# A change to a kernel

A Trainium2 kernel in raw Bass. Each change is traced through the code before it is run; then its result is given, and at the end why.

## The inputs

From the reference program:

~~~python
D_MODEL = 2048
BATCH = 1
SEQ = 512
DEPTH = 1
HEAD_DIM = 128
HEADS_PER_GROUP = 4
DILATED_GROUPS = ((128, 1), (512, 4), (2048, 16))
N_ATTN_HEADS = HEADS_PER_GROUP * len(DILATED_GROUPS)
ATTN_WIDTH = N_ATTN_HEADS * HEAD_DIM
ATTN_OUT_WIDTH = HEADS_PER_GROUP * HEAD_DIM
ATTN_BLOCK = 128
ROPE_THETA = 10000.0
CONV_CHANNELS = D_MODEL // 2
CONV_WIDTH = 31
N_BRANCHES = 2
IN_SPLITS = [ATTN_WIDTH, 2 * ATTN_WIDTH, 3 * ATTN_WIDTH, 3 * ATTN_WIDTH + 2 * CONV_CHANNELS]
IN_COLS = 3 * ATTN_WIDTH + 2 * CONV_CHANNELS + N_BRANCHES * D_MODEL
PEER_HEADS = 8
PEER_N_KEYS = 128
PEER_N_EXPERTS = PEER_N_KEYS * PEER_N_KEYS
PEER_QUERY_DIM = 256
PEER_HALF = PEER_QUERY_DIM // 2
PEER_TOPK = 16
PEER_CHUNK = 128
NORM_EPS = 1e-6
MASK_VALUE = -1e30
kernel_name = 'hybrid_dilated_conformer_peer_block'
_drawn_inputs = setup_inputs
def setup_inputs(seed: int = 0) -> dict:
    key = jax.random.key(seed)
    ks = jax.random.split(key, 20)
    f32 = jnp.float32
    D = D_MODEL
    nrm = lambda k, shape, scale: jax.random.normal(k, shape, f32) * scale
    return {
        'x': nrm(ks[0], (BATCH, SEQ, D), 1.0),
        'c': nrm(ks[1], (BATCH, D), 1.0),
        'positions': (jnp.arange(SEQ, dtype=jnp.int32)[None, :]
                      + jax.random.randint(ks[2], (BATCH, 1), 0, 4096, dtype=jnp.int32)),
        'ada_w': nrm(ks[3], (DEPTH, D, 6 * D), 0.5 * D ** -0.5),
        'ada_b': nrm(ks[4], (DEPTH, 6 * D), 0.01),
        'norm_gains': 1.0 + nrm(ks[5], (DEPTH, 4, D), 0.05),
        'w_in': nrm(ks[6], (DEPTH, D, IN_COLS), D ** -0.5),
        'w_attn_o': nrm(ks[7], (DEPTH, ATTN_OUT_WIDTH, D), ATTN_OUT_WIDTH ** -0.5),
        'conv_w': nrm(ks[8], (DEPTH, CONV_WIDTH, 1, CONV_CHANNELS), CONV_WIDTH ** -0.5),
        'conv_b': nrm(ks[9], (DEPTH, CONV_CHANNELS), 0.01),
        'conv_ln_g': 1.0 + nrm(ks[10], (DEPTH, CONV_CHANNELS), 0.05),
        'conv_ln_b': nrm(ks[11], (DEPTH, CONV_CHANNELS), 0.01),
        'w_conv_o': nrm(ks[12], (DEPTH, CONV_CHANNELS, D), CONV_CHANNELS ** -0.5),
        'w_out': nrm(ks[13], (DEPTH, D, D), D ** -0.5),
        'peer_w_q': nrm(ks[14], (DEPTH, D, PEER_HEADS * PEER_QUERY_DIM), D ** -0.5),
        'peer_sub_keys': nrm(ks[15], (DEPTH, PEER_HEADS, 2, PEER_N_KEYS, PEER_HALF), PEER_HALF ** -0.5),
        'peer_down': nrm(ks[16], (DEPTH, PEER_N_EXPERTS, D), D ** -0.5),
        'peer_up': nrm(ks[17], (DEPTH, PEER_N_EXPERTS, D), (PEER_HEADS * PEER_TOPK) ** -0.5),
    }
def setup_inputs(seed=0):
    import zlib
    import numpy as np
    out = dict(_drawn_inputs(seed))
    spreads = {}
    factors = {'conv_ln_b': 3.607}
    for name, (base, spread) in spreads.items():
        noise = np.random.default_rng([zlib.crc32(name.encode()), seed]).standard_normal(out[name].shape)
        drawn = base * np.exp(spread * noise) if base else spread * noise
        out[name] = __import__('jax').numpy.asarray(drawn.astype(out[name].dtype))
    for name, factor in factors.items():
        out[name] = (out[name] * factor).astype(out[name].dtype)
    return out
~~~

## The kernel

This version passes the check below. Parts that the changes do not touch are left out, as marked.

~~~python
import concourse.bass as bass
from concourse import mybir
from contextlib import ExitStack
import itertools
D = 2048
S = 512
P = 128
DH = 128
HG = 4
NG = 3
DILATIONS = (1, 4, 16)
AW = NG * HG * DH
CC = D // 2
CW = 31
CO = CC // P
PH = 8
TK = 16
KT = D // P
TT = S // P
NT = 512
EPS = 1e-6
SCALE = float(DH) ** -0.5
MASK = -1e30
LOWEST = -3.4028235e38
GLU0 = 3 * AW
# ... lines 26 to 32 stand in the diff
UP_LAG = 22
WIDE = 208
END = BLOCKS + 64
C_ID = 0
C_ONE = C_ID + P
C_SEL = C_ONE + P
C_INV = C_SEL + P
C_SGN = C_INV + 1
C_EPS = C_SGN + 1
C_IOTA = C_EPS + 1
C_M0 = C_IOTA + TK
C_M1 = C_M0 + TT * 2 * P
C_M2 = C_M1 + P
C_END = C_M2 + P
S_C = 0
S_ADAB = S_C + KT
S_GAIN = S_ADAB + 6 * KT
S_CB = S_GAIN + 4 * KT
S_LG = S_CB + CO
# ... lines 52 to 76 left out
                v += 4
            else:
                a += 4
    return done, act, dve
DONE, ATOOK, VTOOK = tail_counts()
def chunk_ends():
    out, plain = [], 0
    for c in range(len(STAGES)):
        for kind, i, k in tail_groups(c):
            for _ in range(k - 1):
                plain += 1
                out.append((False, plain))
            if k:
                out.append((True, DONE[c, kind, i] + 4))
    return out
ENDS = chunk_ends()
LAST = len(STAGES) - 1
TAIL_END = DONE[LAST, "sc", 3] + 4
# ... lines 95 to 102 stand in the diff
    assert len(out) == len(ENDS) - ALONE
    return out
def reached(chunks):
    return PACE[chunks - 1 - ALONE] if chunks > ALONE else 0
PACE = block_pace()
def slot_table(count, *spans):
    table, fills, last = [], {}, {}
    for b in range(count):
        at, slots = max(span for span in spans if span[0] <= b)
        s = (b - at) % slots
        table.append((s, fills.get(s, 0), last.get(s)))
        fills[s] = fills.get(s, 0) + 1
        last[s] = b
    return table
# ... lines 117 to 124 stand in the diff
        on_dve |= {(5 + 3 * g, 2), (5 + 3 * g, 3), (6 + 3 * g, 0), (6 + 3 * g, 1), (6 + 3 * g, 2)}
    count, n = {}, [0, 0]
    for chunk in itertools.product(range(13), range(4)):
        n[chunk in on_dve] += 1
        count[chunk] = n[chunk in on_dve]
    return on_dve, count
LOW_ON_DVE, LOW_COUNT = low_counts()
EARLY = (3, 4, 7, 10)
class Steps:
    def __init__(self, eng, sem):
        self.eng, self.sem, self.n = eng, sem, 0
    def did(self, ins):
        ins.then_inc(self.sem, 1)
        self.n += 1
        return self.n
    def seen(self, value):
        self.eng.wait_ge(self.sem, value)
    def link(self, ins):
        self.seen(self.did(ins))
def block_kernel(nc, x, ada_w, w_in, w_attn_o, w_conv_o, w_out, w_q, down, up, keysT, pos, small, const, out):
# ... lines 145 to 152 left out
    with ctx:
        def sem(name):
            return ctx.enter_context(nc.semaphore(name))
        FRONT = 112
        front = ctx.enter_context(nc.sbuf_tensor("front", [P, FRONT * 256], fp32))
# ... lines 158 to 160 left out
        ps = psum[:, :].rearrange("p (b n) -> p b n", b=8)
        KB = 256
        def view(kb, *dims):
            size = 1
            for d in dims:
                size *= d
            where, start = (front, int(kb * KB)) if kb < FRONT else (back, int(kb * KB) - FRONT * KB)
            a = where[:, start:start + size]
            if len(dims) == 2:
                return a.rearrange("p (a b) -> p a b", a=dims[0])
            if len(dims) == 3:
                return a.rearrange("p (a b c) -> p a b c", a=dims[0], b=dims[1])
            return a
# ... lines 174 to 185 left out
        junk0 = view(32, D)
        xt = view(112, TT, D)
# ... lines 188 to 211 left out
        csil = view(201.5, KT)
# ... lines 213 to 219 left out
        conv_sum = [view(203.5 + 2 * b, S) for b in range(2)]
        stats = view(203.5, TT, NG, 2 * HG)
        coef = view(204, TT, NG, HG)
        stat_m = view(204.3, TT, HG)
        stat_d = view(204.5, TT, HG)
        ident = cst[:, C_ID:C_ID + P]
        ones = cst[:, C_ONE:C_ONE + P]
        same = cst[:, C_SEL:C_SEL + P]
        mask0 = cst[:, C_M0:C_M0 + TT * 2 * P].rearrange("p (b k) -> p b k", b=TT)
        mask1 = [None, cst[:, C_M1:C_M1 + P], cst[:, C_M2:C_M2 + P]]
        inv_freq = cst[:, C_INV:C_INV + 1]
        sgn = cst[:, C_SGN:C_SGN + 1]
        eps = cst[:, C_EPS:C_EPS + 1]
        iota = cst[:, C_IOTA:C_IOTA + TK]
        sc_w = sml[:, S_CW:S_CW + CO * CW].rearrange("p (c j) -> p c j", c=CO)
        gain = sml[:, S_GAIN:S_GAIN + 4 * KT].rearrange("p (g k) -> p g k", g=4)
        adab = sml[:, S_ADAB:S_ADAB + 6 * KT].rearrange("p (g k) -> p g k", g=6)
        tring = [view(kb, 4, NT) for kb in T_KB]
# ... lines 238 to 244 stand in the diff
        keys = [view(104, KT, P), view(169, KT, P)]
        sc = [view(kb, KT, P) for kb in (169, 144, 152, 144)]
        row = view(191, S - P)
        h2r = view(177, D)
        diag = view(24, 32, 32)
        g3r = view(28, NT)
        zs = view(30, NT)
        d_row = [view(kb, D) for kb in D_KB]
        u_row = [view(kb, D) for kb in U_KB]
        M = 193 + C_M0 / KB
        hot = view(M, 4 * TK, TK)
        idx4 = view(M + 4, 2, P).bitcast(u32)
        cand = view(202.5, 2, TK * TK)
        gate4 = view(204.5, 2, P)
        gate = view(205.5, PH, TK)
        v12 = view(206, HG, TK)
        i12 = view(206.25, HG, TK).bitcast(u32)
        i12f = view(206.5, HG, TK)
        picked = view(206.75, 2, 2, TK)
        pair = view(207, 2, 2, TK).bitcast(u32)
        pairf = view(207.25, 2 * 2 * TK)
        top = view(207.5, 2, TK)
        topi = view(207.625, 2, TK).bitcast(u32)
        den = view(202.4, 2)
        rden = view(202.42, 2)
        zq = view(202.44, 4)
        pre = view(202.1, 2, TK)
        gel = view(202.225, 2, TK)
        actv = view(201.5, 2, TK)
        scr_o = nc.dram_tensor("attn_parts", [NG, S, OW], fp32, kind="Internal").ap()
        consts_in = sem("consts_in")
        pos_in = sem("pos_in")
        x_in = [sem(f"x_in{t}") for t in range(TT)]
        ada_in = [sem(f"ada_in{s}") for s in range(4)]
# ... lines 279 to 285 stand in the diff
        early_done = sem("early_done")
        early_read = sem("early_read")
        w_in_sem = [sem(f"w_in{s}") for s in range(4)]
        w_used = sem("w_used")
        w_high_done, w_low_done, w_low_dve = sem("w_high_done"), sem("w_low_done"), sem("w_low_dve")
        h_high = sem("h_high")
        csil_ready = sem("csil_ready")
        xn_ready = sem("xn_ready")
        std_ready = sem("std_ready")
        xT_done = sem("xT_done")
        modT_done = sem("modT_done")
        ab_ready = sem("ab_ready")
        hT_ready = sem("hT_ready")
        angle_ready = sem("angle_ready")
        trig_ready = sem("trig_ready")
        proj_done = sem("proj_done")
        sig_ready = sem("sig_ready")
        glu_ready = sem("glu_ready")
        rope_ready = sem("rope_ready")
# ... lines 305 to 331 left out
        h_joined = sem("h_joined")
        t_in = [sem(f"t_in{s}") for s in range(len(T_KB))]
# ... lines 334 to 353 left out
        g3_done = sem("g3_done")
        g3_ready = sem("g3_ready")
# ... lines 356 to 372 left out
        def _(sp):
            def ada_load(q):
                for i in range(4):
                    for j in range(2):
                        n = 8 * q + 2 * i + j
                        if n >= 4:
                            sp.wait_ge((ada_used, ada_summed)[j], n // 2 - 1)
                        c0 = (1 - j) * D + q * NT
                        nc.sync.dma_start(first_ada[n % 4], ada_w[i * NT:(i + 1) * NT, c0:c0 + NT]
# ... lines 382 to 385 left out
            def early_load(G, half):
                phase = EARLY.index(G)
                j, q = phase // 2, 2 * (phase % 2) + half
                for i in range(4):
                    n = 8 * phase + 4 * half + i
                    if n >= 4:
                        sp.wait_ge(early_used, n - 3)
                    nc.sync.dma_start(early_ada[phase][i], ada_w[i * NT:(i + 1) * NT, (2 + j) * D + q * NT:(2 + j) * D + (q + 1) * NT]
                                      .rearrange("(k p) c -> p k c", p=P)).then_inc(early_in[i], 16)
            def w_load(c0, G):
                for s in range(4):
                    if G - 1 in EARLY and s == 0:
                        if G - 1 == EARLY[1]:
                            sp.wait_ge(glu_ready, 8)
                        if G - 1 > EARLY[1]:
                            heads = HG * ((G - 5) // 3)
                            sp.wait_ge(pv_done, heads)
                            sp.wait_ge(z_ready, heads)
                        early_load(G - 1, 0)
                    if s < 3:
                        sp.wait_ge(w_used, 3 * (G - 1) + s + 1)
                    else:
                        sp.wait_ge(proj_done, 4 * G)
                    chunk(s, c0)
                    if G - 1 in EARLY and s == 0:
                        early_load(G - 1, 1)
            for q in range(4):
                ada_load(q)
                chunk(q, GLU0 + CC)
            w_load(GLU0, 1)
            w_load(GLU0 + CC + NT, 2)
            w_load(GLU0 + NT, 3)
            for g in range(NG):
                for part in range(3):
                    w_load(g * NT + part * AW, 4 + 3 * g + part)
            at = 0
            def put(dst, src):
                nonlocal at
                s, _, prev = T_SLOT[at]
                if prev is not None:
                    whole, value = ENDS[prev]
                    sp.wait_ge(g_done if whole else t_used, value)
                nc.sync.dma_start(dst[s], src).then_inc(t_in[s], 16)
                at += 1
            def rows(w, r0, n, c0):
                put([r[:, 0:n // P, :] for r in tring], w[r0:r0 + n, c0:c0 + NT].rearrange("(k p) c -> p k c", p=P))
            def stores(J):
                sp.wait_ge(out_ready, J + 1)
                r0 = 32 * J
                for c in range(4):
                    nc.sync.dma_start(out[r0:r0 + 32, c * NT:(c + 1) * NT], zs[32 * c:32 * c + 32, :]).then_inc(out_stored, 16)
            stored = 0
            def behind():
                nonlocal stored
                while 32 * stored + 62 <= reached(at - 7):
                    stores(stored)
                    stored += 1
            sp.wait_ge(proj_done, 52)
            nc.sync.dma_start(keys[0].rearrange("p k c -> p (k c)"), keysT).then_inc(keys_in, 16)
            for c, (kind, t0, n) in enumerate(STAGES):
                if kind == "mix":
                    for cg in range(4):
# ... lines 448 to 450 left out
                        for s in range(4):
                            rows(w_in, s * NT, NT, GATE0 + D + cg * NT)
# ... lines 453 to 459 left out
                else:
                    if NTH[c] == 1:
                        sp.wait_ge(routed, 4)
# ... lines 463 to 473 left out
                            behind()
            for J in range(stored, GROUPS):
                stores(J)
            sp.wait_ge(out_stored, 64 * GROUPS)
        @block.gpsimd
        def _(pool):
            def low(G, s):
                pool.wait_ge(w_high_done, 4 * G + s + 1)
                nc.gpsimd.tensor_tensor(wl[s], ring[s], wh[s % 2].bitcast(fp32), ALU.subtract).then_inc(w_low_done, 1)
            for s in range(4):
                low(0, s)
                for k in range(4 * s, 4 * s + 4):
                    pool.wait_ge(h_high, k + 1)
                    nc.gpsimd.tensor_tensor(x_low[:, k, :], h_tmp[k % 2], x_high[:, k, :].bitcast(fp32),
                                            ALU.subtract).then_inc(hT_ready, 1)
            for G in range(1, 13):
                for s in range(4):
                    if (G, s) not in LOW_ON_DVE:
# ... lines 492 to 501 stand in the diff
                    out=row_, out_offset=None, in_=table[:, :],
                    in_offset=bass.IndirectOffsetOnAxis(ap=idx4[:, t % 2, c:c + 1], axis=0),
                ).then_inc(into, 16)
            pool.wait_ge(ada2_used, 2 * KT)
            for i in range(BLOCKS + UP_LAG):
                if i < BLOCKS:
                    s, _, prev = D_SLOT[i]
                    if i % 128 < 32 and i % 8 == 0:
                        pool.wait_ge(routed, 4 * (i // 128) + i % 128 // 8 + 1)
                    if prev is not None:
                        pool.wait_ge(dots_done, prev + 1)
                    if i == WIDE:
                        pool.wait_ge(g_done, TAIL_END)
                    gather(down, d_row[s], i, d_in[s])
                b = i - UP_LAG
                if b >= 0:
                    s, _, prev = U_SLOT[b]
                    if prev is not None:
# ... lines 520 to 524 left out
        def _(pe):
# ... lines 526 to 534 left out
            def columns(bank, at, sums, count):
                for k in range(count):
                    ins = mm(ps[:, bank, at + k:at + k + 1], sums[:, k * P:(k + 1) * P], ones[:, 0:1], True, True)
# ... lines 538 to 584 left out
            def shift_rows(q, i):
# ... lines 586 to 589 left out
                for kk in range(4):
                    ins = mm(ps[32 * kk:32 * kk + 32, 3, :], csil[:, 4 * i + kk:4 * i + kk + 1].to_broadcast([P, 32]),
# ... lines 592 to 697 left out
            def modulation_columns(j):
# ... lines 699 to 702 left out
                pe.wait_ge(ada2_used, KT * (j - 1))
                columns(7, KT * j, acc[j % 2], KT).then_inc(adaT_done, 1)
            def g3_rows():
                pe.wait_ge(modc_ready, 3)
                for kb in range(4):
                    for c in range(4):
                        ins = mm(ps[32 * c:32 * c + 32, 7, kb * P:(kb + 1) * P],
                                 modc[:, 3, 4 * c + kb:4 * c + kb + 1].to_broadcast([P, 32]), ident, True, True)
                ins.then_inc(g3_done, 1)
            def h2_quarter(J, i):
                if i or J:
                    pe.wait_ge(h2r_ready, 4 * J + i)
                else:
                    pe.wait_ge(g3_ready, 1)
# ... lines 717 to 762 left out
            def chunk_in():
                s, fills, _ = T_SLOT[chunk_at]
# ... lines 765 to 792 left out
            def mix(c):
                _, t0, n = STAGES[c]
                for cg in range(4):
                    if cg:
                        group(4, 4, hT, plain, t0, n, dve_took, VTOOK[c, "co", cg - 1])
                    elif c == 0:
                        pe.wait_ge(h_joined, 1)
                        group(4, 4, hT, plain, t0, n, None, 0)
                        ln_squares()
                    else:
                        pe.wait_ge(h_joined, 4)
# ... lines 804 to 818 left out
            def rest(c):
# ... lines 820 to 833 left out
                    elif i == 0:
                        group(4, 4, mixT, mix_at, t0, n, act_took, ATOOK[c - 1, "sc", 3], before)
                    else:
                        group(4, 4, mixT, mix_at, t0, n, act_took, ATOOK[c, "out", i - 1], before)
                    if r == 0 and i == 0:
                        modulation_columns(3)
                pe.wait_ge(act_took, ATOOK[c, "out", 3] + 4)
                squares(sqt, 4, False, True).then_inc(ss_done, 1)
                for t in range(n // P):
                    x_t = x_row[chunk_in()]
                    for m in range(4):
                        if t:
                            pe.wait_ge(dve_took, VTOOK[c, "x", t - 1] + m + 1)
                        for k in range(4):
                            ins = nc.tensor.transpose(ps[:, m, k * P:(k + 1) * P], x_t[:, (4 * m + k) * P:(4 * m + k + 1) * P], ident)
                        ins.then_inc(g_done, 1)
                    chunk_at += 1
                for kk in range(8):
                    pe.wait_ge(sq2_ready, 8 * r + kk + 1)
# ... lines 853 to 858 stand in the diff
                    def scores():
                        for m in range(4):
                            pe.wait_ge(act_took, ATOOK[c, "q", i] + m + 1)
                            for t in range(n // P):
                                ins = mm(ps[:, m, t * P:(t + 1) * P], sqt[:, m, t * P:(t + 1) * P], keys[min(r, 1)][:, 4 * i + m, :], True, True)
                            ins.then_inc(g_done, 1)
                    if i == 0:
                        group(4, 4, hT, plain, t0, n, dve_took, VTOOK[c, "x", n // P - 1], None, scores)
# ... lines 867 to 874 stand in the diff
                    rest(c)
            retrieve(END)
        @block.scalar
        def _(act):
            st = Steps(act, act_step)
            A = nc.scalar.activation
            nc.scalar.dma_start(sml, small).then_inc(consts_in, 16)
            nc.scalar.dma_start(cst, const).then_inc(consts_in, 16)
            nc.scalar.dma_start(cosT.bitcast(i32), pos[0:1, :].to_broadcast([P, S])).then_inc(pos_in, 16)
            for t in range(TT):
                nc.scalar.dma_start(xt[:, t, :], x[t * P:(t + 1) * P, :]).then_inc(x_in[t], 16)
            act.wait_ge(consts_in, 32)
            A(csil, sml[:, S_C:S_C + KT], ACT.Silu).then_inc(csil_ready, 1)
            for t in range(TT):
                act.wait_ge(x_in[t], 16)
                st.link(A(junk0, xt[:, t, :], ACT.Square, accum_out=ssq[:, t:t + 1]))
            A(std[:, 0:TT], ssq[:, 0:TT], ACT.Sqrt, scale=1.0 / D, bias=eps).then_inc(std_ready, 1)
            act.wait_ge(angle_ready, 1)
            A(sinT, rt1, ACT.Sin).then_inc(trig_ready, 1)
            A(cosT, rt2, ACT.Sin).then_inc(trig_ready, 1)
            def first_high(G, s):
# ... lines 896 to 901 left out
                A(wh[s % 2], ring[s], ACT.Copy).then_inc(w_high_done, 1)
            for q in range(4):
                first_high(0, q)
                act.wait_ge(ab_ready, q + 1)
                for k in range(4 * q, 4 * q + 4):
# ... lines 907 to 909 left out
                    st.link(A(h_tmp[k % 2], ps[:, k % 3, :], ACT.Identity, scale=colA[:, k:k + 1], bias=colB[:, k:k + 1]))
                    A(x_high[:, k, :], h_tmp[k % 2], ACT.Copy).then_inc(h_high, 1)
            for i in range(2):
                first_high(2 * i + 1, 0)
                for m in range(4):
# ... lines 915 to 917 left out
                    A(sig[:, m, :], ps[:, 4 + m, :], ACT.Sigmoid).then_inc(sig_ready, 1)
# ... lines 919 to 926 left out
            for g in range(NG):
# ... lines 928 to 931 left out
                for t in range(TT):
# ... lines 933 to 935 left out
                    A(v_sb[:, t, :], ps[:, 4 + t, :], ACT.Copy).then_inc(v_ready, 1)
                if more:
                    first_high(7 + 3 * g, 1)
                def exps(h):
                    H = HG * g + h
                    act.wait_ge(centred, H + 1)
                    A(sm[h % 2][:, :, W0:], sm[h % 2][:, :, W0:], ACT.Exp).then_inc(p_ready, 1)
                exps(0)
                for h in range(HG):
# ... lines 945 to 949 left out
                    if g == 0:
                        A(probT[h % 2][:, 1:, :], T_[:, 1:, :], ACT.Copy).then_inc(pT_ready, 1)
                    else:
                        odd = T_.rearrange("p (b two) k -> p b two k", two=2)[:, :, 1, :]
                        A(probT[h % 2].rearrange("p (b two) k -> p b two k", two=2)[:, :, 1, :], odd, ACT.Copy).then_inc(pT_ready, 1)
# ... lines 955 to 959 left out
                    A(o_sb[:, :, h * DH:(h + 1) * DH], ps[:, 6 + h % 2, :].rearrange("p (b d) -> p b d", b=TT), ACT.Copy).then_inc(o_ready, 1)
# ... lines 961 to 977 left out
            A(coef, coef, ACT.Exp).then_inc(gexp_ready, 1)
            for c in range(CO):
                act.wait_ge(ln_centred, c + 1)
                A(sq[:, c, :], cv[:, c, :], ACT.Square).then_inc(ln_sq, 1)
            def conv_activation():
                act.wait_ge(ln_var, 1)
                A(ln_std, ln_std, ACT.Sqrt).then_inc(ln_std_ready, 1)
                for c in range(CO):
                    act.wait_ge(ln_norm, c + 1)
                    A(cv[:, c, :], cv[:, c, :], ACT.Silu, scale=sml[:, S_LG + c:S_LG + c + 1],
                      bias=sml[:, S_LB + c:S_LB + c + 1]).then_inc(convT_ready, 1)
            def attention_turned(t):
                act.wait_ge(attnT_done, t + 1)
                A(attnT[:, :, t * P:(t + 1) * P], ps[:, 4 + t % 2, :].rearrange("p (h d) -> p h d", h=HG), ACT.Copy).then_inc(attnT_ready, 1)
            def gate_exp(t, n):
                act.wait_ge(gap2_ready, 4 * t + n + 1)
                g_ = gate[:, 2 * n:2 * n + 2, :]
                A(g_, g_, ACT.Exp).then_inc(exp2_ready, 1)
            def h2_quarters(J):
                for i in range(4):
# ... lines 998 to 1000 left out
                    A(h2r[:, i * NT:(i + 1) * NT], ps[:, 7, :], ACT.Copy).then_inc(h2r_ready, 1)
            def unit_gelu(n):
                act.wait_ge(dots_done, 16 * (n + 1))
                A(gel[:, n % 2, :], pre[:, n % 2, :], ACT.Gelu).then_inc(gelu_ready, 1)
            def block_weights(b):
# ... lines 1006 to 1010 left out
                A(diag[:, b % 32, :], same[:, 0:32], ACT.Copy, scale=actv[:, n % 2, b % 16:b % 16 + 1]).then_inc(diag_ready, 1)
            def z_squares(J):
# ... lines 1013 to 1015 left out
                A(ps[:, 7, :], ps[:, 4 + J % 2, :], ACT.Square, accum_out=zq[:, 0:1]).then_inc(zsq_ready, 1)
            def z_std(J):
                act.wait_ge(zss_done, J + 1)
                A(zq[:, 1:2], ps[:, 7, 0:1], ACT.Sqrt, scale=1.0 / D, bias=eps).then_inc(zstd_ready, 1)
            pos_ = 0
            def retrieve(upto):
                nonlocal pos_
                while pos_ < upto:
# ... lines 1024 to 1039 left out
                    if t == TT - 1 and b % 128 >= 44 and (b % 128 - 44) % 24 == 0 and n < 4:
                        gate_exp(t, n)
# ... lines 1042 to 1047 left out
            def mix(c):
                _, t0, n = STAGES[c]
                tok = slice(t0, t0 + n)
                for cg in range(4):
                    passed(3)
                    for m in range(4):
                        act.wait_ge(g_done, DONE[c, "ga", cg] + m + 1)
                        A(mixT[:, mix_at(4 * cg + m), tok], ps[:, m, 0:n], ACT.Sigmoid).then_inc(act_took, 1)
# ... lines 1056 to 1058 left out
                    for m in range(4):
# ... lines 1060 to 1064 left out
                        A(sgc[:, m, 0:n], ps[:, m, 0:n], ACT.Sigmoid).then_inc(act_took, 1)
# ... lines 1066 to 1069 left out
            def rest(c):
                (_, t0, n), r = STAGES[c], NTH[c]
                tok = slice(t0, t0 + n)
                for i in range(4):
                    passed(3)
                    for m in range(4):
                        act.wait_ge(g_done, DONE[c, "out", i] + m + 1)
                        A(hT[:, 4 * i + m, tok], ps[:, m, 0:n], ACT.Copy)
                        if i == 0 and m == 0 and STAGES[c - 1][0] == "mix":
                            act.wait_ge(mix_ready, 16 * (NTH[c - 1] + 1))
                        if i and m == 0:
                            act.wait_ge(sqs_used, 10 * r + i)
                        A(sqt[:, m, 0:n], ps[:, m, 0:n], ACT.Square).then_inc(act_took, 1)
                    passed(1)
                act.wait_ge(ss_done, 2 * r + 1)
                A(row[:, 0:n], ps[:, 6, 0:n], ACT.Sqrt, scale=1.0 / D, bias=eps).then_inc(std2_ready, 1)
                act.wait_ge(dve_took, VTOOK[c, "x", n // P - 1] + 4)
                for kk in range(8):
                    if kk >= 2:
                        act.wait_ge(sqs_used, 10 * r + 3 + kk - 1)
                    A(sqt[:, 2 * (kk % 2):2 * (kk % 2) + 2, 0:n], mixT[:, 2 * kk:2 * kk + 2, tok], ACT.Square).then_inc(sq2_ready, 1)
                act.wait_ge(ss_done, 2 * r + 2)
                A(row[:, 0:n], ps[:, 6, 0:n], ACT.Sqrt, scale=1.0 / D, bias=eps).then_inc(std2_ready, 1)
                passed(n // P)
# ... lines 1094 to 1099 stand in the diff
                        act.wait_ge(g_done, DONE[c, "q", i] + m + 1)
                        if m == 0 and i:
                            act.wait_ge(g_done, DONE[c, "sc", i - 1] + 4)
                        A(sqt[:, m, 0:n], ps[:, m, 0:n], ACT.Copy).then_inc(act_took, 1)
                    for m in range(4):
                        act.wait_ge(g_done, DONE[c, "sc", i] + m + 1)
                        for t in range(t0 // P, (t0 + n) // P):
# ... lines 1107 to 1119 stand in the diff
                    rest(c)
            retrieve(END)
        @block.vector
        def _(dve):
            st = Steps(dve, dve_step)
            V = nc.vector
            dve.wait_ge(consts_in, 32)
            dve.wait_ge(pos_in, 16)
            st.link(V.tensor_copy(rt1, cosT.bitcast(i32)))
            st.link(V.tensor_scalar(rt1, rt1, inv_freq, None, ALU.mult))
            st.link(V.tensor_scalar(rt2, rt1, 1.0 / TWO_PI, ROUND, ALU.mult, ALU.add))
            st.link(V.tensor_scalar(rt2, rt2, ROUND, None, ALU.subtract))
            for c in (PI_C1, PI_C2, PI_C3):
                st.link(V.scalar_tensor_tensor(rt1, rt2, -c, rt1, ALU.mult, ALU.add))
            st.link(V.tensor_scalar(rt2, rt1, TWO_PI / 4, None, ALU.add))
            st.link(V.tensor_scalar(cosT, rt2, TWO_PI / 2, -TWO_PI, ALU.is_gt, ALU.mult))
            st.link(V.tensor_tensor(rt2, rt2, cosT, ALU.add))
            st.link(V.tensor_scalar(rt1, rt1, PI, -PI, ALU.min, ALU.max))
# ... lines 1138 to 1144 left out
            for q in range(4):
                for i in range(4):
                    n = 8 * q + 2 * i
                    dve.wait_ge(ada_in[n % 4], 16 * (n // 4 + 1))
                    for kk in range(4):
                        total, part = first_sum[0], first_ada[n % 4][:, kk, :]
                        weight = csil[:, 4 * i + kk:4 * i + kk + 1]
                        if i == 0 and kk == 0:
                            ins = V.tensor_scalar(total, part, weight, None, ALU.mult)
                        else:
# ... lines 1155 to 1158 left out
                            ins = V.scalar_tensor_tensor(total, part, weight, total, ALU.mult, ALU.add)
# ... lines 1160 to 1169 left out
                st.link(V.tensor_tensor(colA[:, ks], ps[:, 3, 0:4], adab[:, 1, ks], ALU.add))
                st.link(V.scalar_tensor_tensor(colA[:, ks], colA[:, ks], 1.0, gain[:, 0, ks], ALU.add, ALU.mult))
                V.tensor_tensor(colB[:, ks], ps[:, 3, 4:8], adab[:, 0, ks], ALU.add).then_inc(ab_ready, 1)
# ... lines 1173 to 1178 left out
            def conv_pair(c0, lows, early=None):
# ... lines 1180 to 1182 left out
                for j in range(1, CW):
                    for c in (c0, c0 + 1):
                        total, tap, src = conv_sum[c - c0], sc_w[:, c, j:j + 1], u[:, c, j:j + S]
                        if j == 1:
                            last[c] = st.did(V.tensor_scalar(total, src, tap, sml[:, S_CB + c:S_CB + c + 1], ALU.mult, ALU.add))
                        else:
                            st.seen(last[c])
                            last[c] = st.did(V.scalar_tensor_tensor(total, src, tap, total, ALU.mult, ALU.add))
# ... lines 1191 to 1194 left out
                for c in (c0, c0 + 1):
                    st.seen(last[c])
                    V.scalar_tensor_tensor(cv[:, c, :], cv[:, c, :], sc_w[:, c, 0:1], conv_sum[c - c0],
                                           ALU.mult, ALU.add).then_inc(conv_ready, 1)
            def early_condition(G):
                phase = EARLY.index(G)
                for half in range(2):
# ... lines 1202 to 1205 left out
                    for i in range(4):
                        n = 8 * phase + 4 * half + i
                        dve.wait_ge(early_in[i], 16 * (n // 4 + 1))
                        for k in range(4):
                            part, weight = early_ada[phase][i][:, k, :], csil[:, 4 * i + k:4 * i + k + 1]
# ... lines 1211 to 1213 left out
                            else:
# ... lines 1215 to 1218 left out
                                ins = V.scalar_tensor_tensor(total, part, weight, total, ALU.mult, ALU.add)
# ... lines 1220 to 1223 left out
            def early_modulation(G, bank):
# ... lines 1225 to 1227 left out
                V.tensor_tensor(modc[:, j, ks], ps[:, bank, 0:8], adab[:, 2 + j, ks], ALU.add).then_inc(early_read, 1)
# ... lines 1229 to 1238 left out
            def rope(dst, g, h, bank, n):
# ... lines 1240 to 1246 left out
                if dil == 1:
                    ins = V.tensor_tensor(o, rt1, rt2, ALU.add)
                else:
                    ins = V.tensor_tensor(o.rearrange("p (r l) -> p l r", r=TT), rt1.rearrange("p (l r) -> p l r", r=TT),
                                          rt2.rearrange("p (l r) -> p l r", r=TT), ALU.add)
# ... lines 1252 to 1254 left out
            for g in range(NG):
# ... lines 1256 to 1266 left out
                for h in range(HG):
# ... lines 1268 to 1274 left out
                    V.scalar_tensor_tensor(part, S_[:, :, W0:], SCALE, m_, ALU.mult, ALU.add).then_inc(s_read, 1)
# ... lines 1276 to 1282 left out
                    V.tensor_reduce(o_sb[:, :, HG * DH + HG + h], part, AX, ALU.add).then_inc(z_ready, 1)
            dve.wait_ge(proj_done, 52)
            tokens0 = slice(0, P)
            V.tensor_tensor(hT[:, :, tokens0], x_high[:, :, tokens0].bitcast(fp32), x_low[:, :, tokens0].bitcast(fp32),
                            ALU.add).then_inc(h_joined, 1)
            dve.wait_ge(lnsum_done, 1)
            for c in range(CO):
                V.scalar_tensor_tensor(cv[:, c, :], ps[:, 7, :], -1.0 / CC, cv[:, c, :], ALU.mult, ALU.add).then_inc(ln_centred, 1)
            for t in range(1, TT):
                tokens_t = slice(t * P, (t + 1) * P)
                V.tensor_tensor(hT[:, :, tokens_t], x_high[:, :, tokens_t].bitcast(fp32), x_low[:, :, tokens_t].bitcast(fp32),
                                ALU.add).then_inc(h_joined, 1)
# ... lines 1295 to 1303 left out
            st.link(V.tensor_tensor(stat_d, zz_[:, :, 0, :], zz_[:, :, 1, :], ALU.add))
            st.link(V.tensor_tensor(stat_d, stat_d, zz_[:, :, 2, :], ALU.add))
# ... lines 1306 to 1310 left out
            V.tensor_scalar(ln_std, ps[:, 7, :], 1.0 / CC, EPS, ALU.mult, ALU.add).then_inc(ln_var, 1)
# ... lines 1312 to 1315 left out
            for t in range(TT):
                dve.wait_ge(og_in[t], 16)
                for g in range(NG):
                    for h in range(HG):
# ... lines 1320 to 1324 left out
                        else:
                            dve.wait_ge(og_used, HG * (NG * t + g - 1) + h + 1)
                            ins = V.scalar_tensor_tensor(dst, part, cf, dst, ALU.mult, ALU.add)
                        ins.then_inc(og_used, 1)
            def modulation(j):
                if j < 2:
                    dve.wait_ge(early_read, len(EARLY))
                else:
                    dve.wait_ge(adaT_done, j - 1)
                    ins = V.tensor_tensor(modc[:, j, :], ps[:, 7, KT * j:KT * (j + 1)], adab[:, 2 + j, :], ALU.add)
                if j == 1:
                    return
                if j == 3:
                    st.link(ins)
                if j in (0, 3):
                    ins = V.tensor_tensor(modc[:, j, :], modc[:, j, :], gain[:, 1 if j == 0 else 3, :], ALU.mult)
                elif j == 2:
                    st.link(ins)
                    ins = V.scalar_tensor_tensor(modc[:, 2, :], modc[:, 2, :], 1.0, gain[:, 2, :], ALU.add, ALU.mult)
                ins.then_inc(modc_ready, 1)
# ... lines 1345 to 1356 stand in the diff
                    st.did(V.max(vals[:, i, 0:8], src[:, i, :]))
                st.seen(st.n)
                for i in range(count):
                    st.did(V.max_index(inds[:, i, 0:8], vals[:, i, 0:8], src[:, i, :]))
                st.seen(st.n)
            def next8(vals, inds, src, count):
                for i in range(count):
                    st.did(V.match_replace(src[:, i, :], vals[:, i, 0:8], src[:, i, :], LOWEST))
                st.seen(st.n)
                for i in range(count):
                    st.did(V.max(vals[:, i, 8:16], src[:, i, :]))
                st.seen(st.n)
                for i in range(count):
                    st.did(V.max_index(inds[:, i, 8:16], vals[:, i, 8:16], src[:, i, :]))
                st.seen(st.n)
            def in_blocks(buf, t, j, s, n):
                at = 32 * j + 8 * n
                return buf[32 * s:32 * s + 32, t % 2, at:at + 8].rearrange("p (h q) -> p h q", h=2)
            def route(t, n, step):
# ... lines 1376 to 1381 left out
                elif step == 2:
                    st.did(V.tensor_copy(i12f, i12))
                    for hh in range(2):
                        a_ = v12[:, 2 * hh, :].unsqueeze(2).to_broadcast([P, TK, TK])
                        b_ = v12[:, 2 * hh + 1, :].unsqueeze(1).to_broadcast([P, TK, TK])
                        st.did(V.tensor_tensor(cand[:, hh, :].rearrange("p (a b) -> p a b", a=TK), a_, b_, ALU.add))
# ... lines 1388 to 1396 left out
                elif step == 4:
# ... lines 1398 to 1401 left out
                    st.link(V.tensor_reduce(picked.rearrange("p h b s -> p (h b s)"), hot, AX, ALU.add))
                else:
                    for j in range(4):
                        for s in range(4):
                            rows = picked[32 * j:32 * j + 32].rearrange("p h b (q s) -> p h b q s", s=4)
                            ins = V.scalar_tensor_tensor(in_blocks(idx4, t, j, s, n), rows[:, :, 0, :, s], float(P),
                                                         rows[:, :, 1, :, s], ALU.mult, ALU.add)
                    ins.then_inc(routed, 1)
            def gates(t, n):
                dve.wait_ge(exp2_ready, 4 * t + n + 1)
                g_ = gate[:, 2 * n:2 * n + 2, :]
                st.link(V.tensor_reduce(den, g_, AX, ALU.add))
                st.link(V.reciprocal(rden, den))
                for j in range(4):
                    for s in range(4):
                        rows = g_[32 * j:32 * j + 32].rearrange("p h (q s) -> p h q s", s=4)
                        ins = V.tensor_tensor(in_blocks(gate4, t, j, s, n), rows[:, :, :, s],
                                              rden[32 * j:32 * j + 32].unsqueeze(2).to_broadcast([32, 2, 4]), ALU.mult)
                ins.then_inc(gate_ready, 1)
            def dot(b):
# ... lines 1422 to 1425 left out
                V.tensor_tensor_reduce(d_row[s], d_row[s], h2r, 1.0, 0.0, ALU.mult, ALU.add,
                                       pre[:, b // 16 % 2, b % 16:b % 16 + 1]).then_inc(dots_done, 1)
            def unit_act(n):
# ... lines 1429 to 1432 left out
                at = 16 * (n % 8)
                V.tensor_tensor(actv[:, n % 2, :], gel[:, n % 2, :], gate4[:, n // 8 % 2, at:at + 16], ALU.mult).then_inc(act_ready, 1)
            def finish(J):
# ... lines 1436 to 1438 left out
                else:
                    dve.wait_ge(g3_ready, 1)
                st.link(V.reciprocal(zq[:, 2:3], zq[:, 1:2]))
                V.scalar_tensor_tensor(zs, ps[:, 4 + J % 2, :], zq[:, 2:3], g3r, ALU.mult, ALU.mult).then_inc(z_read, 1)
                dve.wait_ge(z_read, J + 1)
                dve.wait_ge(x2r_done, J + 1)
                V.tensor_tensor(zs, zs, ps[:, 7, :], ALU.add).then_inc(out_ready, 1)
            pos_ = 0
            def retrieve(upto):
                nonlocal pos_
                while pos_ < upto:
# ... lines 1450 to 1459 left out
                    if t == TT - 1 and b % 128 >= 28 and n < 4:
# ... lines 1461 to 1463 left out
                        if step == 20:
                            gates(t, n)
# ... lines 1466 to 1471 left out
            def mix(c):
                _, t0, n = STAGES[c]
                tok = slice(t0, t0 + n)
                for cg in range(4):
# ... lines 1476 to 1490 left out
                    for m in range(4):
                        dve.wait_ge(dve_took, VTOOK[c, "co", cg] + m + 1)
                        mixed = mixT[:, mix_at(4 * cg + m), tok]
                        V.tensor_tensor(mixed, mixed, sgc[:, m, 0:n], ALU.add).then_inc(mix_ready, 1)
# ... lines 1495 to 1504 left out
            def rest(c):
# ... lines 1506 to 1515 left out
                for t in range(n // P):
                    tokens_t = slice(t0 + t * P, t0 + (t + 1) * P)
                    for m in range(4):
                        dve.wait_ge(g_done, DONE[c, "x", t] + m + 1)
                        for k in range(4):
                            ins = V.scalar_tensor_tensor(mixT[:, 4 * m + k, tokens_t], hT[:, 4 * m + k, tokens_t],
                                                         modc[:, 0, 4 * m + k:4 * m + k + 1], ps[:, m, k * P:(k + 1) * P],
                                                         ALU.mult, ALU.add)
                        ins.then_inc(dve_took, 1)
                passed(n // P)
                dve.wait_ge(std2_ready, 2 * r + 2)
                dve.wait_ge(dve_took, VTOOK[c, "x", n // P - 1] + 4)
                st.link(V.reciprocal(row[:, 0:n], row[:, 0:n]))
                for i in range(4):
                    V.tensor_tensor(hT[:, 4 * i:4 * i + 4, tok], mixT[:, 4 * i:4 * i + 4, tok],
                                    row[:, 0:n].unsqueeze(1).to_broadcast(wide), ALU.mult).then_inc(h2n_ready, 1)
                for i in range(4):
                    passed(4)
# ... lines 1534 to 1542 stand in the diff
                else:
                    rest(c)
            retrieve(END)
_OUT = ((1, S, D), "float32")
def constants():
    import numpy as np
    c = np.zeros((P, C_END), np.float32)
    c[:, C_ID:C_ID + P] = np.eye(P)
    c[:, C_ONE:C_ONE + P] = 1.0
    c[:, C_SEL:C_SEL + P] = np.arange(P)[:, None] % 32 == np.arange(P)[None, :] % 32
    q = np.arange(P)[:, None]
    k = np.arange(P)[None, :]
    m0 = np.zeros((P, TT, 2 * P), np.float32)
    m0[:, :, :P] = np.where(k >= q, 0.0, MASK)[:, None, :]
    m0[:, 0, :P] = MASK
    m0[:, :, P:] = np.where(k <= q, 0.0, MASK)[:, None, :]
    c[:, C_M0:C_M0 + TT * 2 * P] = m0.reshape(P, -1)
    c[:, C_M1:C_M1 + P] = np.where(k <= q, 0.0, MASK)
    c[:, C_M2:C_M2 + P] = np.where((k <= q) & (k % 4 == q % 4), 0.0, MASK)
# ... lines 1562 to 1567 left out
def kernel(x, c, positions, ada_w, ada_b, norm_gains, w_in, w_attn_o, conv_w, conv_b, conv_ln_g, conv_ln_b,
# ... lines 1569 to 1579 left out
    ins = {
        "x": np.asarray(x)[0], "ada_w": np.asarray(ada_w)[0], "w_in": np.asarray(w_in)[0],
# ... lines 1582 to 1590 left out
    out = nc.dram_tensor("out_0", (S, D), mybir.dt.float32, kind="ExternalOutput").ap()
    block_kernel(nc, *args, out)
    r = run_bass_kernel_spmd(nc, [arrays], core_ids=[0])
    return r.results[0]["out_0"].reshape(1, S, D)
~~~

## The check

Each version is built for the chip and then run in the instruction-level simulator with its race detector on. The run must end, and the outputs must be finite and agree with the reference within bounds. A version can fail by a data race, a semaphore race, a deadlock, NaN or inf, wrong values, a read of memory that it has not written, or a refusal by the build. The simulator fills memory that was never written with NaN and refuses most reads of bytes that still belong to an earlier tile.

## Change 1, to the kernel above

~~~diff
--- before.py
+++ after.py
@@ -26,7 +26,7 @@
 GATE0 = GLU0 + 2 * CC
 STAGES = (("mix", 0, P), ("rest", 0, P), ("mix", P, S - P), ("rest", P, P), ("rest", 2 * P, S - 2 * P))
 NTH = [sum(k == kind for k, _, _ in STAGES[:c]) for c, (kind, _, _) in enumerate(STAGES)]
-FIRST = 2
+FIRST = 1
 GROUPS = TT * 4
 BLOCKS = GROUPS * 32
 LAG = 24
@@ -95,8 +95,10 @@
 def tail_chunks(c):
     return sum(k for _, _, k in tail_groups(c))
 ALONE = sum(tail_chunks(c) for c in range(FIRST))
+DEEP = sum(tail_chunks(c) for c in range(2))
 def block_pace():
-    out = [(i + 1) * 100 // 48 for i in range(48)] + [101 + i for i in range(16)] + [118]
+    out = [0] * 25 + [8] * 4 + [16] * 4
+    out += [16 + (i + 1) * 84 // 48 for i in range(48)] + [101 + i for i in range(16)] + [118]
     out += [120, 123, 126, 128] + [128 + 8 * min(i, 2) for i in (1, 2, 3) for _ in range(4)]
     out += [144 + 3 * (i + 1) // 2 for i in range(16)] + [172, 176]
     out += [176 + 3 * (i + 1) // 2 for i in range(16)]
@@ -117,8 +119,8 @@
 D_KB, U_KB = (64, 72, 80, 160, 0, 8), (88, 96, 104, 16, 169)
 D_SLOT = slot_table(BLOCKS, (0, 3), (128, 4), (WIDE, len(D_KB)))
 U_SLOT = slot_table(BLOCKS, (0, 3), (WIDE, len(U_KB)))
-T_KB = (0, 8, 16, 24, 96)
-T_SLOT = slot_table(len(ENDS), (0, len(T_KB)), (ALONE, 3))
+T_KB = (0, 8, 16, 88, 96)
+T_SLOT = slot_table(len(ENDS), (0, len(T_KB)), (DEEP, 3))
 def low_counts():
     on_dve = {(2, 2), (2, 3), (3, 0), (3, 1)}
     for g in range(NG):
@@ -238,7 +240,7 @@
         x_row = [view(kb, D) for kb in T_KB]
         hT = view(32, KT, S)
         mixT = view(112, KT, S)
-        ada_ring = [view(64 + 8 * s, D) for s in range(4)]
+        ada_ring = [view(64 + 8 * s, D) for s in range(3)]
         acc = [view(169 + 8 * s, D) for s in range(2)]
         sgc = view(185, HG, S)
         sqt = view(185, HG, S - P)
@@ -279,7 +281,7 @@
         ada_used = sem("ada_used")
         ada_summed = sem("ada_summed")
         shift_copied = sem("shift_copied")
-        ada2_in = [sem(f"ada2_in{s}") for s in range(4)]
+        ada2_in = [sem(f"ada2_in{s}") for s in range(3)]
         ada2_used = sem("ada2_used")
         early_in = [sem(f"early_in{s}") for s in range(4)]
         early_used = sem("early_used")
@@ -492,10 +494,10 @@
                         low(G, s)
             pool.wait_ge(h_joined, 4)
             for n in range(2 * KT):
-                if n >= 4:
-                    pool.wait_ge(ada2_used, n - 3)
+                if n >= 3:
+                    pool.wait_ge(ada2_used, n - 2)
                 j, i = 2 + n // KT, n % KT
-                nc.gpsimd.dma_start(ada_ring[n % 4], ada_w[i * P:(i + 1) * P, (2 + j) * D:(3 + j) * D]).then_inc(ada2_in[n % 4], 16)
+                nc.gpsimd.dma_start(ada_ring[n % 3], ada_w[i * P:(i + 1) * P, (2 + j) * D:(3 + j) * D]).then_inc(ada2_in[n % 3], 16)
             def gather(table, row_, b, into):
                 t, c = b // 128, b % 128
                 nc.gpsimd.indirect_dma_start(
@@ -853,6 +855,8 @@
                     ins = squares(sqt[:, 2 * (kk % 2):2 * (kk % 2) + 2, :], 2, kk == 0, kk == 7)
                     ins.then_inc(sqs_used if kk < 7 else ss_done, 1)
                 retrieve(reached(chunk_at))
+                if r == 0:
+                    g3_rows()
                 pe.wait_ge(h2_ready, KT * (r + 1))
                 pe.wait_ge(keys_in, 16 if r == 0 else 32)
                 for i in range(4):
@@ -867,8 +871,6 @@
                     else:
                         group(4, 4, hT, plain, t0, n, act_took, ATOOK[c, "sc", i - 1], None, scores)
             for c, (kind, _, _) in enumerate(STAGES):
-                if c == FIRST:
-                    g3_rows()
                 if kind == "mix":
                     mix(c)
                 else:
@@ -1094,6 +1096,9 @@
                 for k in range(KT):
                     act.wait_ge(h2n_ready, 4 * r + k // 4 + 1)
                     A(hT[:, k, tok], hT[:, k, tok], ACT.Identity, scale=modc[:, 2, k:k + 1], bias=modc[:, 1, k:k + 1]).then_inc(h2_ready, 1)
+                if r == 0:
+                    act.wait_ge(g3_done, 1)
+                    A(g3r, ps[:, 7, :], ACT.Copy).then_inc(g3_ready, 1)
                 for i in range(4):
                     passed(3)
                     for m in range(4):
@@ -1107,13 +1112,11 @@
                             ins = A(sc[t][:, 4 * i + m, :], ps[:, m, t * P - t0:(t + 1) * P - t0], ACT.Copy)
                         ins.then_inc(act_took, 1)
                     passed(1)
-                    if i:
+                    if r and i:
                         gate_exp(r, i - 1)
-                gate_exp(r, 3)
+                for i in (range(3, 4) if r else range(4)):
+                    gate_exp(r, i)
             for c, (kind, _, _) in enumerate(STAGES):
-                if c == FIRST:
-                    act.wait_ge(g3_done, 1)
-                    A(g3r, ps[:, 7, :], ACT.Copy).then_inc(g3_ready, 1)
                 if kind == "mix":
                     mix(c)
                 else:
@@ -1345,12 +1348,12 @@
             def condition(j, first, last):
                 for i in range(first, last):
                     n = KT * (j - 2) + i
-                    dve.wait_ge(ada2_in[n % 4], 16 * (n // 4 + 1))
+                    dve.wait_ge(ada2_in[n % 3], 16 * (n // 3 + 1))
                     if i == 0:
-                        ins = V.tensor_scalar(acc[j % 2], ada_ring[n % 4], csil[:, 0:1], None, ALU.mult)
+                        ins = V.tensor_scalar(acc[j % 2], ada_ring[n % 3], csil[:, 0:1], None, ALU.mult)
                     else:
                         dve.wait_ge(ada2_used, n)
-                        ins = V.scalar_tensor_tensor(acc[j % 2], ada_ring[n % 4], csil[:, i:i + 1], acc[j % 2], ALU.mult, ALU.add)
+                        ins = V.scalar_tensor_tensor(acc[j % 2], ada_ring[n % 3], csil[:, i:i + 1], acc[j % 2], ALU.mult, ALU.add)
                     ins.then_inc(ada2_used, 1)
             def first8(vals, inds, src, count):
                 for i in range(count):
@@ -1534,9 +1537,10 @@
                     dve.wait_ge(act_took, ATOOK[c, "sc", i] + 4)
                     for step in range(6):
                         route(r, i, step)
-                    if i:
+                    if r and i:
                         gates(r, i - 1)
-                gates(r, 3)
+                for i in (range(3, 4) if r else range(4)):
+                    gates(r, i)
             for c, (kind, _, _) in enumerate(STAGES):
                 if kind == "mix":
                     mix(c)
~~~

### Trace

1. The diff in order.
 - `FIRST` 2→1: alters `ALONE` and the chunk at which block retrieval starts.
 - `DEEP` is new. `block_pace` gains 33 leading entries and rescales the next 48.
 - `T_KB` slot 3 moves from 24 to 88. The narrowing of `T_SLOT` to three slots moves from `ALONE` to `DEEP`.
 - `ada_ring` and `ada2_in` go from four to three, with matching modulo and waits on Pool and DVE.
 - `g3_rows` (PE, bank 7) and the `g3r` copy (ACT) move from the stage loop into `rest` with `r == 0`.
 - `gate_exp` and `gates` for r = 0 run after the loop over four groups of two heads.

2. Does the pace table still have the right length? Stage 1 is `("rest", 0, P)`: "out" takes 4×4 = 16 chunks, "x" takes n//P = 1, "q" takes 16, so 33. The new entries are 25 + 4 + 4 = 33. The rescaled part ends at 16 + 48*84//48 = 100, as before. The assertion `len(out) == len(ENDS) - ALONE` holds, with `ALONE` smaller by the same 33.

3. When do blocks run in stage 1? The 25 zeros cover out, x and q groups 0 and 1. The chunks of q group 2 allow 8 positions, those of group 3 allow 16. Blocks 0–7 need `routed` 1 and blocks 8–15 need `routed` 2. DVE increments those after groups 0 and 1, before `passed(4)` of groups 2 and 3. Pool asks for values already produced by earlier DVE instructions, so this makes no cycle.

4. Does moving `g3_rows` leave `h2_quarter(0, 0)` unserved? PE first calls `retrieve(reached(chunk_at))` with 17 stage chunks done, which is PACE 0, so no block is issued. Then `g3_rows` waits `modc_ready` 3. `modulation_columns(3)` was issued on PE after out group 0, and `modulation(3)` on DVE is called in an unprinted line. ACT waits `g3_done`, copies bank 7 and increments `g3_ready`; `h2_quarter` waits on that. The old modulation values in bank 7 are read before `modc_ready` reaches 3. On the printed lines the order holds, apart from where DVE calls `modulation(3)`.

5. `g3r` is `view(28, NT)`, 28–30, and `diag` is 24–28. They would lie under the old T slot 24–32, still in use in stage 1. Slot 3 now sits at 88–96, so that overlap is gone.

6. The ada ring: three slots at 64–88. For n = 3, Pool waits `ada2_used` 1; for n = 31 it waits 30, so load 28, the slot's previous load, has been consumed. DVE waits `16 * (n // 3 + 1)` on `ada2_in[n % 3]`: n = 31 gives slot 1, value 176, the eleventh load of that slot. One load per semaphore is in flight. The counts agree.

7. Do U gathers collide with T slots 88, 96 or with `keys[0]` at 104? U block 0 is issued at i = 22, after D gather 22. That gather reuses the slot of block 19 and waits `dots_done` 20. Dot 19 needs retrieval past 16, and PACE first exceeds 20 at 16 + 3*84//48 = 21, in stage 2. DVE gets there only after routing group 3, hence after `act_took` for its scores, hence after every stage-1 chunk and `keys[0]` were consumed. From `DEEP` on T uses only 0, 8, 16. That suspicion closes on `pool.wait_ge(dots_done, prev + 1)`.

8. `h2r` at 177–185 covers `acc[1]`, used for j = 3. Its reader is `columns(7, ...)`; `adaT_done`, `modc_ready`, `g3_done` and `g3_ready` chain it to the first quarter. The deferred gates use separate slices `2*n:2*n+2`, and DVE and ACT keep the same head order, so `exp2_ready` and `gate_ready` count as before.

9. The other half of moving T slot 3: who owns 88–96 at its first fill? SP starts the puts after `sp.wait_ge(proj_done, 52)` and the `keys[0]` load. In `put`, the first five chunks have `prev` None, so none waits. They go to 0, 8, 16, 88, 96. Stage 0 and cg 0 come first; the unprinted lines 448–450 have the room of a plain weight loop and one more put, but their text is not shown.

10. What lived in 64–96? Pool holds its old ring over those 32 units behind `pool.wait_ge(h_joined, 4)`. That wait means that something read by the four joins must be finished there. The joins are `V.tensor_tensor(hT[:, :, tokens_t], x_high[:, :, tokens_t]..., x_low[:, :, tokens_t]...)`. `x_high` and `x_low` are indexed as KT by S float32, 16*512 = 8192 elements, 32 units each. `hT` is 32–64. The old T slots, 0–32 and 96–104, and `keys[0]`, 104–112, needed only `proj_done` 52 and stay clear of 32–96. Two 32-unit arrays fill 32–96 exactly, and the Pool wait fits one of them at 64–96. Their lines are left out, so this placement is inferred from the waits.

11. Is the fill of 88 ordered after the joins? `proj_done` 52 releases SP and DVE alike. DVE then joins only tokens 0–127. Tokens 128–511 follow `dve.wait_ge(lnsum_done, 1)` and eight centring instructions over `cv`. SP's fourth put waits for neither. With the operand at 64–96, units 88–96 hold k = 12..15 for all 512 tokens, so the DMA writes bytes that all four joins read. The Trainium skill says engines run in parallel and synchronize only through semaphores, so program text order between SP and DVE gives nothing.

12. Could PE close it? PE's `h_joined` waits, 1 in stage 0 and 4 in later mix stages, gate its matmuls, not SP's fourth put. The reuse wait `g_done if whole else t_used` applies only from the sixth chunk. The h_joined wait stays on Pool, whose ring no longer reaches 88, and no such wait moves to SP.

13. Weighing: pace length, ring of three, g3 order, U slots and deferred gates close. The open fault is T slot 3 at 88, filled from `proj_done` 52 on while DVE still reads the high/low operands there; a printed wait protects that range only on Pool. The detector should meet this early in the tail. Wrong `hT` values for k = 12..15 could follow, but the unordered write and reads come first. The remaining doubt is the unprinted placement of `x_high` and `x_low`, and lines 448–450. The forecast is a data race.

Verdict before the run: it fails with a data race (chance of passing: 21 in 100).

### Result

The version failed with a data race.

~~~text
RaceCondition: Single-core race (core 0)
READ(x_low_51) without proper synchronization with prior op WRITE(front) that updates t_in3 to 16, but this READ only waited on t_in3 >= 0. The prior op is SDMA packets on HWDGE queue of SP (qSPDynamicHW) engines 0,1,2,3,4,5,6,7,8,9,10,11,12,13,14,15 (#120 on engine 0).
Prior Instruction I-286 :  SP DMACopy out=[dt.float32@front_set+22528:[[28672, 128], [512, 4], [1, 512]]] in=[dt.float32@in_w_in_set+16521728:[[10752, 128], [1376256, 4], [1, 512]]] queue=qSPDynamicHW mode=Copy oob_is_err=True cce_op=AluOpType.bypass single_packet=False ant_dge_precooked=True  update:S[t_in3]+=16
Current Instruction I-20195 : DVE TensorTensor wait:S[proj_done]>=52 out=[dt.float32@front_set+8192:[[28672, 128], [512, 16], [1, 128]]] in=[dt.float32@x_high_50_set:[[8192, 128], [512, 16], [1, 128]], dt.float32@x_low_51_set:[[8192, 128], [512, 16], [1, 128]]] op=AluOpType.add  update:S[h_joined]++1
~~~

## Trying a fix

Step 11 found this fault: I-286 is SP's fourth put, filling T slot 3 at 88 and raising `t_in3` to 16, and I-20195 is the token 0–127 join reading `x_low`. The repair orders that first fill after all four joins, through `h_joined` 4 on SP.

~~~diff
--- before.py
+++ after.py
@@ -428,4 +428,6 @@
                     whole, value = ENDS[prev]
                     sp.wait_ge(g_done if whole else t_used, value)
+                if at == 3:
+                    sp.wait_ge(h_joined, 4)
                 nc.sync.dma_start(dst[s], src).then_inc(t_in[s], 16)
                 at += 1
~~~

All four joins now finish before slot 3 is written; later fills of 88 follow on the same queue's wait. A cycle would need `lnsum_done` to depend on the fourth chunk. Its sums likely precede `mix(0)` on PE, since `ln_squares` follows the first group directly, so none is expected. The remaining risk is a second fault in the moved `g3_rows`, the early blocks or unprinted views, which this early race would have hidden. Chance of passing: 72 in 100.

The patched version passed the check.

The run confirms that SP's `h_joined` wait orders the first fill of 88 after all four joins, without a deadlock, in the simulator (not run on a chip). The patch cures the fault. It gives up issuing the fourth and later chunk loads while the joins run, the fifth too, though its slot at 96 needed no such wait. That `lnsum_done` does not depend on the fourth chunk was inferred, because its lines are left out; a run that ends bears it out, since such a dependence would have been a cycle.

## Why change 1 failed

The Trainium skill's architecture page decides it: engines run in parallel and synchronize only through semaphores, and `proj_done` 52 released SP and DVE alike. Before the change, slot 3 lay at 24 and unit 88 belonged to the fourth `ada_ring` slot, loaded behind `pool.wait_ge(h_joined, 4)`. A chip would be harmed too: the DMA can overwrite `x_low` before a join reads it (not run).

The trace in hindsight. The forecast reached the real cause. Step 11 decided it, resting on step 9's unwaited fourth fill and step 10's placement. Step 10 inferred that placement from the Pool wait, because the placement lines are left out; step 9 guessed at the unprinted weight loop. The message bears out both where it matters: `x_low` overlaps the write at unit 88, and the source offset, 1536*10752 + 6656, is row 1536 at column `GATE0`, the fourth weight chunk.

One step is false. Step 6 says "for n = 31 it waits 30"; the code waits `n - 2` = 29, which is exactly the consumption of load 28, so its conclusion stands.

The recounts of 33 chunks, slot 1 with value 176, and 21 as the first pace above 20 agree with the code. The patched version passed, so no second fault showed behind the first.

To carry over. When a ring slot moves to a new address, find who last reads those bytes and which engine's wait protected the old user there. When those reads are another engine's, the first fill, having no previous chunk to wait on, must be ordered after them by a wait on the engine that issues it, directly or through another semaphore that follows them.
